# A change to a kernel

A Trainium2 kernel in raw Bass. Each change is traced through the code before it is run; then its result is given, and at the end why.

## The inputs

From the reference program:

~~~python
D_MODEL = 1024
BATCH = 1
SEQ = 512
DEPTH = 2
ROPE_THETA = 10000.0
QBLOCK = 128
NORM_EPS = 1e-6
NEG_INF = -1e30
MLA_HEADS = 8
MLA_Q_LORA = 384
MLA_KV_LORA = 256
MLA_NOPE = 64
MLA_ROPE = 32
MLA_V = 64
SWA_HEADS = 8
SWA_KV_HEADS = 2
SWA_HD = 64
SWA_WINDOW = 128
DIFF_HEADS = 4
DIFF_HD = 64
FOX_HEADS = 8
FOX_HD = 64
FORGET_BIAS_MEAN = 3.0
EVEN_WIDTH = MLA_HEADS * MLA_V + SWA_HEADS * SWA_HD
ODD_WIDTH = DIFF_HEADS * 2 * DIFF_HD + FOX_HEADS * FOX_HD
EVEN_SPLITS = [MLA_Q_LORA, MLA_KV_LORA, MLA_ROPE, SWA_HEADS * SWA_HD,
               SWA_KV_HEADS * SWA_HD, SWA_KV_HEADS * SWA_HD, EVEN_WIDTH]
ODD_SPLITS = [DIFF_HEADS * 2 * DIFF_HD, DIFF_HEADS * 2 * DIFF_HD, DIFF_HEADS * 2 * DIFF_HD,
              FOX_HEADS * FOX_HD, FOX_HEADS * FOX_HD, FOX_HEADS * FOX_HD, FOX_HEADS, ODD_WIDTH]
EVEN_IN = sum(EVEN_SPLITS)
ODD_IN = sum(ODD_SPLITS)
N_MIXERS = 2
CONV_WIDTH = 31
HGRN_HEADS = 8
HGRN_DK = D_MODEL // HGRN_HEADS
CHUNK = 64
D_FF = 4 * D_MODEL
def setup_inputs(seed=0):
    out = dict(first_inputs(seed))
    for name, value in second_inputs(seed + 1).items():
        if name != "x":
            out[name + "_2"] = value
    return out
def setup_inputs(seed=0):
    import zlib
    import numpy as np
    out = dict(_drawn_inputs(seed))
    spreads = {}
    factors = {'b_ada': 2.865,
     'g_pre': 4.902,
     'g_post': 6.233,
     'ev_q_norm': 8.0,
     'ev_kv_norm': 8.0,
     'ev_sinks': 8.0,
     'od_subln': 34.402,
     'norm1_g_2': 4.009,
     'ada_b_2': 2.728,
     'conv_dw_b_2': 21.962,
     'conv_ln_g_2': 5.139,
     'conv_ln_b_2': 43.147,
     'hgrn_lb_logits_2': 8.0,
     'hgrn_gn_g_2': 6.204,
     'norm2_g_2': 4.842}
    for name, (base, spread) in spreads.items():
        noise = np.random.default_rng([zlib.crc32(name.encode()), seed]).standard_normal(out[name].shape)
        drawn = base * np.exp(spread * noise) if base else spread * noise
        out[name] = __import__('jax').numpy.asarray(drawn.astype(out[name].dtype))
    for name, factor in factors.items():
        out[name] = (out[name] * factor).astype(out[name].dtype)
    return out
~~~

## The kernel

This version passes the check below. Parts that the changes do not touch are left out, as marked.

~~~python
import numpy as np
import concourse.bass as bass
from concourse import mybir
from contextlib import ExitStack
F32, F32R, BF16, U8 = mybir.dt.float32, mybir.dt.float32r, mybir.dt.bfloat16, mybir.dt.uint8
ALU, ACT, AX = mybir.AluOpType, mybir.ActivationFunctionType, mybir.AxisListType
P, S, D = 128, 512, 1024
C = D // P
NT = S // P
RING = 4
RAW_RING = 3
# ... lines 12 to 18 stand in the diff
TAPS = 31
# ... lines 20 to 22 left out
    at, where = 0, {}
# ... lines 24 to 27 left out
VECTORS, NV = columns([
# ... lines 29 to 32 left out
TABLES, NTAB = columns([("ident", P), ("ones", P), ("perm64", P), ("perm96", P), ("causal", P),
# ... lines 34 to 38 left out
        at, n = TABLES[name]
# ... lines 40 to 53 left out
    for name, dim, rows in (("64", 64, np.arange(P)), ("96", 32, np.arange(64, 96))):
# ... lines 55 to 80 left out
        at, n = VECTORS[name]
# ... lines 82 to 99 left out
def weight_tiles(I):
# ... lines 101 to 107 left out
    for rows in (slice(512, 1024), slice(0, 512)):
# ... lines 109 to 128 left out
    for n, t in enumerate(out):
# ... lines 130 to 136 stand in the diff
    return np.ascontiguousarray(np.broadcast_to(np.stack([I["c"][0], I["c_2"][0]])[None], (P, 2, D)))
N_TILES = 20 + 16 + 16 + 33 + 8 + 24 + 64 + 48 + 64
N_ADA = 144
PARTITION_END = 229344
class Signal:
    def __init__(self, sem):
        self.sem, self.total = sem, 0
    def take(self, n):
        m = Mark(self.sem, self.total)
        self.total += n
        return m
class Mark:
    def __init__(self, sem, base):
        self.sem, self.base = sem, base
    def at(self, k, less=0):
        return k + (self.base - less)
def build(nc, x_in, vec_in, tab_in, mask_in, w_in, ada_in, cond_in, out, upto=99):
    ctx = ExitStack()
    with ctx:
        sems = {}
        free_places = {"a_split": 2, "glu": 2}
        def signal(name):
            if name not in sems:
                sems[name] = Signal(ctx.enter_context(nc.semaphore(name)))
                sems[name].total = free_places.get(name, 0)
            return sems[name]
        def sb(name, shape, dt=F32):
            return ctx.enter_context(nc.sbuf_tensor(name, shape, dt))
        XT = sb("xT", [P, C, S])
        hh_at = (nc.sbuf_base + 31) // 32 * 32
        hl_at = hh_at + 4 * C * S
        HH, HL = sb("h_hi", [P, C, S], F32R), sb("h_lo", [P, C, S], F32R)
        assert nc.sbuf_base == hl_at + 4 * C * S
        RAW = sb("w_raw", [P, RAW_RING, D])
        WH, WL = sb("w_hi", [P, RING, D], F32R), sb("w_lo", [P, RING, D], F32R)
        ADA = sb("ada_raw", [P, ADA_RING, D])
        VEC, TAB = sb("vectors", [P, NV]), sb("tables", [P, NTAB])
        MASKS = sb("level_masks", [P, 2, len(LEVELS), P], U8)
        MOD, MODRAW = sb("mod", [P, N_ADA]), sb("mod_sums", [P, N_ADA])
        COND = sb("cond", [P, D])
        GAIN = sb("gains", [P, 64])
# ... lines 178 to 183 left out
        def view(kb, shape, size=None):
            n = int(np.prod(shape))
            a = AR[:, int(kb * 256):int(kb * 256) + n]
            if len(shape) == 1:
                return a
            names = "abcd"[:len(shape)]
            return a.rearrange(f"p ({' '.join(names)}) -> p {' '.join(names)}", **{names[i]: shape[i] for i in range(len(shape))})
        def place_at(name, offset, shape, dt=F32):
            return nc.alloc_sbuf_tensor_at(name, shape, dt, offset=offset)
        bank = [ctx.enter_context(nc.psum_tensor(f"bank{i}", [P, S], F32)) for i in range(8)]
        def vec(name, i=0, n=1):
            at, _ = VECTORS[name]
            return VEC[:, at + i:at + i + n]
        def tab(name, rows=slice(0, P), c0=0, n=None):
# ... lines 198 to 201 left out
        arrived = [ctx.enter_context(nc.semaphore(f"w_arrived{i}")) for i in range(RAW_RING)]
# ... lines 203 to 208 stand in the diff
        w_lo_ready = ctx.enter_context(nc.semaphore("w_lo_ready"))
        tile_done = ctx.enter_context(nc.semaphore("tile_done"))
        ada_summed = ctx.enter_context(nc.semaphore("ada_summed"))
        out_sent = ctx.enter_context(nc.semaphore("out_sent"))
        class Own:
            def __init__(self, name):
                self.sem, self.n = ctx.enter_context(nc.semaphore(name)), 0
# ... lines 216 to 219 left out
        def split_hi(eng, n):
            slot, raw, w = n % RING, n % RAW_RING, tile_width[n]
            eng.wait_ge(arrived[raw], 16 * (n // RAW_RING) + 16)
            eng.wait_ge(tile_done, n + 1)
            nc.scalar.activation(WH[:, slot, 0:w], RAW[:, raw, 0:w], ACT.Copy).then_inc(w_hi_ready, 1)
# ... lines 225 to 231 stand in the diff
        tile_width = []
        bank_read = {}
        def free_bank(pe, mark):
            if mark:
                pe.wait_ge(*mark)
        ada_given = [ADA_FIRST]
        def ada_next(tiles):
            places = {}
            for t in tiles:
                if ada_given[0] < N_ADA:
                    places[t] = (ada_given[0],)
                    ada_given[0] += 1
            return places
        class Stage:
# ... lines 246 to 248 left out
            def dve(self, e): pass
            def pool(self, e): pass
            def pe_step(self, e, i): self.pe(e)
            def act_step(self, e, i): self.act(e)
# ... lines 253 to 260 stand in the diff
                next_tile[0] += count
                tile_width.extend([K * M] * count)
                if isinstance(chunks, Mark):
                    chunks = [after(chunks, k) for k in range(K)]
# ... lines 265 to 271 left out
            def matmuls(self, t, ks):
                slot, o = (self.n0 + t) % RING, bank[self.banks[t]][0:self.M, :]
                for k in ks:
                    cols = slice(k * self.M, (k + 1) * self.M)
                    nc.tensor.matmul(o, WH[:, slot, cols], self.hi(k), start=(k == 0), stop=False)
# ... lines 277 to 289 stand in the diff
                for k in range(p * self.K // self.parts, (p + 1) * self.K // self.parts):
                    if self.chunks and t == 0 and self.chunks[k]:
                        pe.wait_ge(self.chunks[k].sem, self.chunks[k].at(1))
                    last = self.matmuls(t, (k,))
                if p == self.parts - 1:
                    last.then_inc(tile_done, 1)
            def evacuate(self, eng, t):
# ... lines 297 to 303 stand in the diff
                    if self.parts == 1:
                        self.evacuate(act, t)
# ... lines 306 to 312 stand in the diff
                    t = t - 1 if p == 1 or t == self.count else -1
# ... lines 314 to 321 left out
        class Interleaved(Project):
            def pe_part(self, pe, t, part):
                n = self.n0 + t
                if part == 0:
                    pe.wait_ge(w_lo_ready, n + 1 + RING)
                    free_bank(pe, self.before[t])
                last = self.matmuls(t, range(part * self.K // 4, (part + 1) * self.K // 4))
                if part == 3:
                    last.then_inc(tile_done, 1)
# ... lines 331 to 336 left out
        def plain_evac(dst, at, func=ACT.Copy, rows=slice(0, P)):
            place = dst if callable(dst) else lambda k: dst[:, k, :]
            def evac(eng, b, t, j, half, free):
                nc.scalar.activation(place(t + at)[rows, :], b[rows, :], func).then_inc(free.sem, 1)
# ... lines 341 to 358 stand in the diff
            slot = place % ADA_RING
            if a == 48:
                dve.wait_ge(cond_ready.sem, cond_ready.at(2))
            dve.wait_ge(ada_arrived[slot], 16 * (place // ADA_RING + 1))
            nc.vector.tensor_tensor_reduce(ADA[:, slot, :], ADA[:, slot, :], COND[:], 1.0, 0.0, ALU.mult, ALU.add,
                                           MODRAW[:, a:a + 1]).then_inc(ada_summed, 1)
        class ModBias(Stage):
            def __init__(self, first, end):
                self.first, self.end, self.read = first, end, signal("mod_ready").take(1)
            def dve(self, dve):
                dve.wait_ge(ada_summed, self.end)
                n = self.end - self.first
                nc.vector.tensor_tensor(MOD[:, self.first:self.end], MODRAW[:, self.first:self.end], vec("b_ada0", self.first, n), ALU.add).then_inc(self.read.sem, 1)
                dve.wait_ge(self.read.sem, self.read.at(1))
        def norm_scratch(kb):
            return view(kb, (2, S)), view(kb + 4, (2, S)), view(kb + 8, (2, S)), view(kb + 12, (S,)), view(kb + 14, (S,))
        class Norm(Stage):
# ... lines 376 to 437 left out
            def dve_step(self, dve, i):
# ... lines 439 to 472 left out
                if k >= 1:
# ... lines 474 to 476 left out
                    if self.func or not self.bias:
                        h = self.h if self.func else self.t
                        nc.vector.tensor_tensor(lo, h[:, j % 2, :], hi.bitcast(F32), ALU.subtract).then_inc(self.split.sem, 1)
                    else:
                        nc.vector.scalar_tensor_tensor(lo, self.t[:, j % 2, :], self.bias(j), hi.bitcast(F32), ALU.add, ALU.subtract).then_inc(self.split.sem, 1)
        schedule = []
        def run(s):
            for i in range(s.steps):
# ... lines 485 to 492 stand in the diff
                if self._act: self._act(e)
            def dve(self, e):
                if self._dve: self._dve(e)
        cond_ready = signal("cond_ready").take(2)
        consts_ready = signal("consts_ready").take(4)
# ... lines 498 to 520 stand in the diff
        class Tokens(Stage):
            def __init__(self, items, ready=(), banks=(6, 7)):
# ... lines 523 to 585 left out
            def __init__(self, items, on="pool"):
                self.items, self.on, self.steps = items, on, len(items)
                self.copied = signal("keys_copied_" + on).take(len(items))
# ... lines 589 to 757 left out
            def __init__(self, place):
                self.place = place
            def take(self, dve, g, read):
                nc.vector.tensor_copy(self.place(g), bank[7][:]).then_inc(read.sem, 1)
        class Gated:
            def __init__(self, n, gates, tmp, hi, lo, gated):
                self.gates, self.tmp, self.hi, self.lo, self.gated = gates, tmp, hi, lo, gated
                self.done = signal("out_split").take(n)
            def take(self, dve, g, read):
                dve.wait_ge(self.gated.sem, self.gated.at(g + 1))
                if g:
                    dve.wait_ge(self.done.sem, self.done.at(g))
                nc.vector.scalar_tensor_tensor(self.tmp[:], bank[7][:], 0.5, self.gates(g), ALU.mult, ALU.mult).then_inc(read.sem, 1)
                dve.wait_ge(read.sem, read.at(g + 1))
# ... lines 772 to 775 left out
        def weave(*tracks):
            order = []
            for n, (stage, start, every, *span) in enumerate(tracks):
                first, end = span or (0, stage.steps)
                order += [(start + every * (i - first), n, i, stage) for i in range(first, end)]
            for _, _, i, stage in sorted(order, key=lambda o: o[:3]):
                schedule.append((stage, i))
        def gate_gain(l):
            ready = signal("gains").take(1)
            def dve(d):
                nc.vector.tensor_tensor(GAIN[:, 8:16], MOD[:, 24 * l + 16:24 * l + 24], vec("g_post", 8 * l, 8), ALU.mult).then_inc(ready.sem, 1)
                d.wait_ge(ready.sem, ready.at(1))
# ... lines 788 to 791 left out
            def dve(d):
                nc.vector.scalar_tensor_tensor(GAIN[:, 0:8], MOD[:, at + 8:at + 16], 1.0, vec("g_pre", 8 * l, 8), ALU.add, ALU.mult).then_inc(ready.sem, 1)
                d.wait_ge(ready.sem, ready.at(1))
# ... lines 795 to 797 left out
        class GateProject(Project):
            def __init__(self, count, K, M, hi, lo, place, **more):
                self.place, self.turned_on = place, signal("gate_tanh").take(count)
                Project.__init__(self, count, K, M, hi, lo, [], self.times, evac_engine="dve", **more)
            def times(self, dve, b, t, j, half, free):
                dve.wait_ge(self.turned_on.sem, self.turned_on.at(t + 1))
                nc.vector.scalar_tensor_tensor(self.place(t), self.place(t), 1.0, b[:], ALU.add, ALU.mult).then_inc(free.sem, 1)
            def act_step(self, act, i):
                Project.act_step(self, act, i)
                t, p = i // self.parts, i % self.parts
                if t and (p == 1 or t == self.count):
# ... lines 809 to 821 stand in the diff
                      ready=[(after(a1.free, 3), 2)], sums=7)
            tv = Tokens([(Z[:, SV, :], 0, P, VS, after(a1.free, SV))], banks=(6,))
            whole = slice(0, P)
# ... lines 825 to 831 stand in the diff
            swa_out = Gated(4, lambda g: G[:, 4 + g, :], tmp, lambda g: SH[:, g, :], lambda g: SL[:, g, :], gates.free)
            swa = Attention([([(Z[64 * (h % 2):64 * (h % 2) + 64, SQ + h // 2, :], Z[64 * (h % 2):64 * (h % 2) + 64, SV - h // 4, :])],
# ... lines 834 to 840 stand in the diff
            low = slice(64, 96)
            r1 = Rope([(Z[low, KR, :], low, None)] + [(Q[low, h, :], low, after(pq.free, h)) for h in range(8)], "perm96", "cos96", "sin96",
# ... lines 843 to 849 left out
            mla_out = Gated(4, lambda g: G[:, g, :], tmp, lambda g: HH[:, g, :], lambda g: HL[:, g, :], after(gates.free, 4))
            mla = Attention([([(Q[0:96, h, :], KV[0:96, h, :])], (lambda j, h=h: VM[:, j, h, :])) for h in range(8)], 96.0 ** -0.5,
                            mla_out, E, PT, ready=[(swa_out.done, 4)], made={h: (after(r1.roped, h + 1), after(spread.copied, h)) for h in range(8)})
# ... lines 853 to 861 stand in the diff
            return (np0.t_ready, C)
        xready = even_layer()
        class HeadNorm(Stage):
            def __init__(self, items, gates, hi, lo, scale, sq, tmp, sums, ready, gated, free):
# ... lines 866 to 924 left out
        class Split(Stage):
            def __init__(self, src, n, hi, lo, ready):
                self.src, self.n, self.hi, self.lo, self.ready = src, n, hi, lo, ready
                self.high, self.split = signal("o_hi").take(n), signal("o_split").take(n)
# ... lines 929 to 933 left out
            def dve(self, dve):
                for k in range(self.n):
                    dve.wait_ge(self.high.sem, self.high.at(k + 1))
                    nc.vector.tensor_tensor(self.lo[:, k, :], self.src[:, k, :], self.hi[:, k, :].bitcast(F32), ALU.subtract).then_inc(self.split.sem, 1)
        final, final_src = xready, XT[:]
        lam_init = 0.8 - 0.6 * float(np.exp(-0.3))
        def odd_layer(xready):
            mod_gain(1)
            n1 = run(Norm(XT, C, lambda k: GAIN[:, k:k + 1], lambda k: MOD[:, 24 + k:25 + k], HH, HL, 0, ready=[xready]))
# ... lines 943 to 949 stand in the diff
            u, mn, NF, products = Z[0:8, FF, :], view(4, (S,))[0:8, :], view(82, (S,))[0:8, :], view(6, (2, 64))
# ... lines 951 to 958 left out
                step(1, nc.vector.tensor_scalar(u, u, vec("forget")[0:8, :], None, ALU.add))
# ... lines 960 to 971 left out
            def forget_act(a):
# ... lines 973 to 976 left out
                a.wait_ge(fg.sem, fg.at(6))
# ... lines 978 to 984 stand in the diff
                             ready=[(fg, 11), (r1.roped, 8), (tv.copied, 4)], lam=lamcol, dv=P)
            a2 = Project(12, C, P, HH, HL, [], plain_evac(Z, FQ), ada=ada_next(range(12)), banks=(0, 1, 2), parts=4)
# ... lines 987 to 995 left out
                            made={2 * g: (after(a2.free, g), after(a2.free, 4 + g), after(tf.copied, g)) for g in range(4)})
# ... lines 997 to 1002 stand in the diff
            ol = lambda k: HL[:, k, :] if k < 4 else FL[:, k - 4, :]
            yp = run(Project(8, C, P, oh, ol, [(hn.split, 4)], plain_evac(Y, 0), chunks=[None] * 4 + [after(fox_out.done, k) for k in range(4)], ada=ada_next(range(8))))
# ... lines 1005 to 1018 stand in the diff
                g = MOD[:, bass.ds(t + gate_at, 1)]
                nc.vector.scalar_tensor_tensor(x, b[:], g, x, ALU.mult, ALU.add).then_inc(free.sem, 1)
# ... lines 1021 to 1026 stand in the diff
                squared, a_hi, a_split = signal("a_squared").take(8), signal("a_hi").take(8), signal("a_split").take(8)
                relued = signal("relued").take(8)
                def evac(eng, b, t, j, half, free, squared=squared, a_split=a_split, relued=relued):
                    eng.wait_ge(a_split.sem, a_split.at(t, less=1))
                    nc.scalar.activation(R2[:, j % 2, :], b[:], ACT.Relu).then_inc(free.sem, 1)
                    eng.wait_ge(free.sem, free.at(t, less=-1))
                    nc.scalar.activation(A2[:, j % 2, :], R2[:, j % 2, :], ACT.Square).then_inc(squared.sem, 1)
                def work(eng, t, j, half, squared=squared, a_hi=a_hi, a_split=a_split):
                    eng.wait_ge(squared.sem, squared.at(t, less=-1))
                    nc.vector.tensor_copy(AH[:, bass.ds(t, 1), :].rearrange("p a s -> p (a s)"), A2[:, j % 2, :]).then_inc(a_hi.sem, 1)
# ... lines 1037 to 1052 stand in the diff
            padded = signal("u_padded").take(2)
# ... lines 1054 to 1066 left out
            def conv_work(eng, t, j, half):
# ... lines 1068 to 1074 left out
                eng.wait_ge(glu.sem, glu.at(c, less=-1))
                at, _ = VECTORS["dw_w"]
                bat, _ = VECTORS["dw_b"]
                nc.vector.tensor_scalar(y, u[:, 0:S], VEC[:, bass.ds(c * TAPS + at, 1)], VEC[:, bass.ds(c + bat, 1)], ALU.mult, ALU.add).then_inc(taps.sem, 1)
                for tap in range(1, TAPS):
# ... lines 1080 to 1089 stand in the diff
                self.h, self.buf, self.projected, self.woven = h, buf, projected, woven
                self.gated, self.mixed, self.logged = signal("gate_sigmoid").take(2), signal("gate_mixed").take(2), signal("gate_logged").take(2)
                self.kmul = signal("k_scaled").take(2)
            def act(self, act):
                B, K, Q, GF = (self.buf[k] for k in "B K Q GF".split())
# ... lines 1095 to 1114 left out
                    nc.vector.tensor_scalar(self.buf["K"][:, d, :], self.buf["K"][:, d, :], om, None, ALU.mult).then_inc(self.kmul.sem, 1)
# ... lines 1116 to 1120 left out
            def __init__(self, head, SQ, R, T):
                self.head, self.SQ, self.R, self.T = head, SQ, R, T
                self.squared, self.summed, self.rooted, self.applied = (signal(k).take(1) for k in ("o_squared", "o_square_summed", "o_square_read", "o_applied"))
                self.scaled = signal("o_rstd").take(1)
# ... lines 1125 to 1139 left out
        class HgrnHead(Stage):
# ... lines 1141 to 1222 left out
            def dve(self, dve):
                def order3(a, c):
                    return a.rearrange("p (b c) -> p b c", c=c)
                for d in range(2):
                    B = self.B[:, d, :]
# ... lines 1228 to 1292 left out
        def lower_bounds():
# ... lines 1294 to 1316 left out
                nc.scalar.activation(STAT[:, 64:80], STAT[:, 64:80], ACT.Exp).then_inc(s2.sem, 1)
# ... lines 1318 to 1324 stand in the diff
                          E2=view(43, (S,)), AX=view(45, (6 * P,)), VT=view(48, (NT, P)), OS=view(50, (S,)), ET=STAT[:, 90:94])
            T, SQ, R = view(52, (S,)), view(54, (S,)), view(56, (S,))
            OH = view(60, (8, S))
            def head_buffers(h):
                at = 14 * (h % 2)
                return dict(shared, Q=view(at, (S,)), K=view(at + 2, (2, S)), B=view(at + 6, (2, S)), VF=view(at + 10, (S,)), GF=view(at + 12, (S,)))
            def head_evac(buf):
                places = [buf["Q"], buf["B"][:, 0, :], buf["B"][:, 1, :], buf["VF"], buf["GF"]]
# ... lines 1333 to 1339 stand in the diff
                gates = run(Gates(h, buf, pj.free, woven))
# ... lines 1341 to 1347 left out
                tv = run(Tokens([(buf["VF"], 0, P, buf["VT"], None)], ready=ready, banks=(6,)))
                woven = Interleaved(5, C, P, HH, HL, [], head_evac(head_buffers(h + 1))) if h < 7 else None
                head = run(HgrnHead(h, buf, gates, tv, last_norm, woven))
                pj = woven
            run(Do(dve=head.add_directions))
            norm = run(HgrnNorm(head, SQ, R, T))
# ... lines 1354 to 1360 stand in the diff
        if upto >= 3:
# ... lines 1362 to 1374 left out
        @block.sync
        def _(sp):
            def weight(n):
                raw = n % RAW_RING
                sp.wait_ge(w_lo_ready, RING + 1 + n - RAW_RING)
                sp.dma_start(RAW[:, raw, 0:tile_width[n]], w_in[n, :, 0:tile_width[n]]).then_inc(arrived[raw], 16)
            def modulation(a):
                place = a - ADA_FIRST
                slot = place % ADA_RING
                if place >= ADA_RING:
# ... lines 1385 to 1395 stand in the diff
            assert order == list(range(ADA_FIRST, N_ADA))
# ... lines 1397 to 1403 stand in the diff
                    sp.dma_start(COND[:], cond_in[:, 1, :]).then_inc(cond_in_sbuf, 16)
                if a is not None and a + ADA_RING < N_ADA:
                    modulation(a + ADA_RING)
            sp.wait_ge(final[0].sem, final[0].at(final[1]))
            sp.dma_start(out.rearrange("(c p) s -> p c s", p=P), final_src).then_inc(out_sent, 16)
            sp.wait_ge(out_sent, 16)
        @block.tensor
        def _(pe):
            pe.sem_inc(tile_done, RING)
            for name, places in free_places.items():
                if name in sems:
                    pe.sem_inc(sems[name].sem, places)
# ... lines 1416 to 1418 left out
        def _(act):
            for s, i in schedule:
                s.act_step(act, i)
        @block.vector
        def _(dve):
            dve.sem_inc(w_lo_ready, RING)
            for s, i in schedule:
                s.dve_step(dve, i)
        @block.gpsimd
        def _(pool):
# ... lines 1429 to 1433 left out
    I = {k: np.ascontiguousarray(v) for k, v in inputs.items()}
# ... lines 1435 to 1450 left out
~~~

## The check

Each version is built for the chip and then run in the instruction-level simulator with its race detector on. The run must end, and the outputs must be finite and agree with the reference within bounds. A version can fail by a data race, a semaphore race, a deadlock, NaN or inf, wrong values, a read of memory that it has not written, or a refusal by the build. The simulator fills memory that was never written with NaN and refuses most reads of bytes that still belong to an earlier tile.

## Change 1, to the kernel above

~~~diff
--- before.py
+++ after.py
@@ -12,7 +12,6 @@
 AHEAD = RING - 1
 ADA_RING = 2
 ADA_FIRST = 16
-MOD_LATE = 89
 EPS = 1e-6
 MASKED = -1e30
 LEVELS = (64, 32, 16, 8, 4, 2, 1)
@@ -130,7 +129,8 @@
         full[n, :, :t.shape[1]] = t
     return full
 def ada_tiles(I):
-    out = [I["w_ada"][l][:, 128 * j:128 * j + 128].T for l in (0, 1) for j in range(24)]
+    first = [j for k in range(C) for j in (k, C + k)] + list(range(2 * C, 24))
+    out = [I["w_ada"][l][:, 128 * j:128 * j + 128].T for l in (0, 1) for j in (first if l == 0 else range(24))]
     out += [I["ada_w_2"][l][:, 128 * j:128 * j + 128].T for l in (0, 1) for j in range(48)]
     return np.ascontiguousarray(np.stack(out))
 def cond_rows(I):
@@ -203,6 +203,8 @@
         ada_arrived = [ctx.enter_context(nc.semaphore(f"ada_arrived{i}")) for i in range(ADA_RING)]
         first_ada = [ctx.enter_context(nc.semaphore(f"first_ada{i}")) for i in range(ADA_FIRST // 2)]
         cond_in_sbuf = ctx.enter_context(nc.semaphore("cond_in_sbuf"))
+        x_here = Mark(ctx.enter_context(nc.semaphore("x_here")), 0)
+        ones_here = Mark(ctx.enter_context(nc.semaphore("ones_here")), 0)
         vectors_in = ctx.enter_context(nc.semaphore("vectors_in"))
         inputs_in = ctx.enter_context(nc.semaphore("inputs_in"))
         w_hi_ready = ctx.enter_context(nc.semaphore("w_hi_ready"))
@@ -225,7 +227,7 @@
         def split_lo(eng, n):
             slot, raw, w = n % RING, n % RAW_RING, tile_width[n]
             eng.wait_ge(w_hi_ready, n + 1)
-            nc.vector.tensor_tensor(WL[:, slot, 0:w], RAW[:, raw, 0:w], WH[:, slot, 0:w].bitcast(F32), ALU.subtract).then_inc(w_lo_ready, 1)
+            eng.tensor_tensor(WL[:, slot, 0:w], RAW[:, raw, 0:w], WH[:, slot, 0:w].bitcast(F32), ALU.subtract).then_inc(w_lo_ready, 1)
         def after(mark, k):
             return Mark(mark.sem, mark.base + k)
         next_tile = [0]
@@ -253,8 +255,9 @@
             def dve_step(self, e, i): self.dve(e)
             def pool_step(self, e, i): self.pool(e)
         class Project(Stage):
-            def __init__(self, count, K, M, hi, lo, ready, evac, evac_engine="act", dve_work=None, chunks=None, ada=None, banks=(0, 1, 2, 3), parts=1):
-                self.ada, self.parts, self.steps = ada or {}, parts, count * parts + (1 if parts > 1 else 0)
+            def __init__(self, count, K, M, hi, lo, ready, evac, evac_engine="act", dve_work=None, chunks=None, ada=None, banks=(0, 1, 2, 3), parts=1, outer=1):
+                self.ada, self.parts, self.outer = ada or {}, parts, outer
+                self.steps = count * parts + (1 if parts > 1 else 0) - (outer - 1)
                 self.n0, self.count, self.K, self.M = next_tile[0], count, K, M
                 self.hi = hi if callable(hi) else lambda k: hi[:, k, :]
                 self.lo = lo if callable(lo) else lambda k: lo[:, k, :]
@@ -277,13 +280,30 @@
                     nc.tensor.matmul(o, WH[:, slot, cols], self.lo(k), start=False, stop=False)
                     last = nc.tensor.matmul(o, WL[:, slot, cols], self.hi(k), start=False, stop=(k == self.K - 1))
                 return last
+            def place_of(self, i):
+                t, p = i // self.parts, i % self.parts
+                return (t + self.outer - 1 if i else 0), p
+            def first_tiles(self, pe):
+                for k in range(self.K):
+                    for t in range(self.outer):
+                        if k == 0:
+                            pe.wait_ge(w_lo_ready, self.n0 + t + 1 + RING)
+                            free_bank(pe, self.before[t])
+                        if t == 0 and self.chunks[k]:
+                            pe.wait_ge(self.chunks[k].sem, self.chunks[k].at(1))
+                        last = self.matmuls(t, (k,))
+                        if k == self.K - 1:
+                            last.then_inc(tile_done, 1)
             def pe_step(self, pe, i):
-                t, p = i // self.parts, i % self.parts
+                t, p = self.place_of(i)
                 if t == self.count:
                     return
                 if i == 0:
                     for m, k in self.ready:
                         pe.wait_ge(m.sem, m.at(k))
+                    if self.outer > 1:
+                        self.first_tiles(pe)
+                        return
                 if p == 0:
                     pe.wait_ge(w_lo_ready, self.n0 + t + 1 + RING)
                     free_bank(pe, self.before[t])
@@ -297,7 +317,10 @@
                 eng.wait_ge(tile_done, self.n0 + t + 1 + RING)
                 self.evac(eng, bank[self.banks[t]], t, t % RING, t // 2, self.free)
             def act_step(self, act, i):
-                t, p = i // self.parts, i % self.parts
+                t, p = self.place_of(i)
+                for t in range(self.outer) if i == 0 else (t,):
+                    self.act_tile(act, t, p)
+            def act_tile(self, act, t, p):
                 if t < self.count and p == 0 and self.n0 + t + AHEAD < N_TILES:
                     split_hi(act, self.n0 + t + AHEAD)
                 if self.who == "act":
@@ -306,7 +329,10 @@
                     elif t and (p == 1 or t == self.count):
                         self.evacuate(act, t - 1)
             def dve_step(self, dve, i):
-                t, p = i // self.parts, i % self.parts
+                t, p = self.place_of(i)
+                for t in range(self.outer) if i == 0 else (t,):
+                    self.dve_tile(dve, t, p)
+            def dve_tile(self, dve, t, p):
                 if t < self.count and p == min(1, self.parts - 1) and self.n0 + t + AHEAD < N_TILES:
                     split_lo(dve, self.n0 + t + AHEAD)
                 if self.parts > 1:
@@ -341,18 +367,23 @@
             return evac
         class FirstAda(Stage):
             def __init__(self):
-                self.read = signal("mod_ready").take(1)
-            def dve(self, dve):
-                dve.wait_ge(cond_ready.sem, cond_ready.at(1))
-                dve.wait_ge(vectors_in, 16)
-                for t in range(ADA_FIRST):
-                    if t % 2 == 0:
-                        dve.wait_ge(first_ada[t // 2], 16)
+                self.steps = C
+                self.read = signal("mod_ready").take(C)
+                self.gained = signal("gains").take(C)
+            def dve_step(self, dve, k):
+                if k == 0:
+                    dve.wait_ge(cond_ready.sem, cond_ready.at(1))
+                    dve.wait_ge(vectors_in, 16)
+                dve.wait_ge(first_ada[k], 16)
+                for part in range(2):
+                    t, to = 2 * k + part, C * part + k
                     nc.vector.tensor_tensor_reduce(first_tiles[:, t, :], first_tiles[:, t, :], COND[:], 1.0, 0.0, ALU.mult, ALU.add,
-                                                   MODRAW[:, t:t + 1]).then_inc(ada_summed, 1)
-                dve.wait_ge(ada_summed, ADA_FIRST)
-                nc.vector.tensor_tensor(MOD[:, 0:ADA_FIRST], MODRAW[:, 0:ADA_FIRST], vec("b_ada0", 0, ADA_FIRST), ALU.add).then_inc(self.read.sem, 1)
-                dve.wait_ge(self.read.sem, self.read.at(1))
+                                                   MODRAW[:, to:to + 1]).then_inc(ada_summed, 1)
+                dve.wait_ge(ada_summed, 2 * k + 2)
+                nc.vector.tensor_tensor(MOD[:, k:C + k + 1:C], MODRAW[:, k:C + k + 1:C], vec("b_ada0", k, C + 1)[:, ::C], ALU.add).then_inc(self.read.sem, 1)
+                dve.wait_ge(self.read.sem, self.read.at(k + 1))
+                nc.vector.tensor_scalar(GAIN[:, k:k + 1], MOD[:, C + k:C + k + 1], 1.0, vec("g_pre", k), ALU.add, ALU.mult).then_inc(self.gained.sem, 1)
+                dve.wait_ge(self.gained.sem, self.gained.at(k + 1))
         first_tiles = view(0, (ADA_FIRST, D))
         def ada_tile(dve, a):
             place = a - ADA_FIRST
@@ -485,8 +516,10 @@
                 schedule.append((s, i))
             return s
         class Do(Stage):
-            def __init__(self, pe=None, act=None, dve=None):
-                self._pe, self._act, self._dve = pe, act, dve
+            def __init__(self, pe=None, act=None, dve=None, pool=None):
+                self._pe, self._act, self._dve, self._pool = pe, act, dve, pool
+            def pool(self, e):
+                if self._pool: self._pool(e)
             def pe(self, e):
                 if self._pe: self._pe(e)
             def act(self, e):
@@ -498,23 +531,21 @@
         def setup_act(act):
             act.wait_ge(cond_in_sbuf, 16)
             nc.scalar.activation(COND[:], COND[:], ACT.Silu).then_inc(cond_ready.sem, 1)
-            act.wait_ge(vectors_in, 16)
-            act.wait_ge(inputs_in, 48)
+        def first_hi(act):
             for n in range(AHEAD):
                 split_hi(act, n)
+        def first_lo(pool):
+            for n in range(AHEAD):
+                split_lo(pool, n)
         def setup_dve(dve):
-            dve.wait_ge(vectors_in, 16)
-            dve.wait_ge(inputs_in, 48)
+            dve.wait_ge(inputs_in, 32)
             for i, name in enumerate(("ident", "causal", "before")):
                 nc.vector.tensor_copy(BM[:, i, :], tab(name)).then_inc(consts_ready.sem, 1)
             nc.vector.tensor_copy(MASKS[:].rearrange("p a b c -> p (a b c)"), view(64, (2 * len(LEVELS) * P,))).then_inc(consts_ready.sem, 1)
-            for n in range(AHEAD):
-                split_lo(dve, n)
         def constants_pe(pe):
-            pe.wait_ge(inputs_in, 48)
+            pe.wait_ge(inputs_in, 32)
             pe.wait_ge(consts_ready.sem, consts_ready.at(4))
-        run(FirstAda())
-        run(Do(None, setup_act, setup_dve))
+        run(Do(None, setup_act))
         def second_cond_act(act):
             act.wait_ge(cond_in_sbuf, 32)
             nc.scalar.activation(COND[:], COND[:], ACT.Silu).then_inc(cond_ready.sem, 1)
@@ -809,13 +840,13 @@
                     act.wait_ge(tile_done, self.n0 + t + RING)
                     nc.scalar.activation(self.place(t - 1), bank[self.banks[t - 1]][:], ACT.Tanh, scale=0.5).then_inc(self.turned_on.sem, 1)
         def even_layer():
-            run(Do(pe=constants_pe))
-            mod_gain(0)
-            n1 = run(Norm(XT, C, lambda k: GAIN[:, k:k + 1], lambda k: MOD[:, k:k + 1], HH, HL, 0))
+            n1 = Norm(XT, C, lambda k: GAIN[:, k:k + 1], lambda k: MOD[:, k:k + 1], HH, HL, 0,
+                      scratch=(view(72, (2, S)), view(76, (2, S)), None, view(80, (S,)), None), ready=[(x_here, 16), (ones_here, 16)])
+            weave((n1, -1, 0.1, 0, C), (FirstAda(), 0, 1), (n1, 1.5, 1, C, C + 1), (Do(act=first_hi, pool=first_lo), 1.6, 1), (n1, 2.6, 0.75, C + 1, 2 * C + 2))
             G, Q, KV, Z = view(0, (8, S)), view(16, (8, S)), view(32, (8, S)), view(48, (12, S))
             VM, VS, tmp = view(72, (NT, 8, 64)), view(80, (NT, P)), view(82, (S,))
             KR, SK, SV, SQ = 5, 6, 7, 8
-            a1 = Project(12, C, P, HH, HL, [], plain_evac(Z, 0), chunks=n1.split, ada=ada_next(range(12)))
+            a1 = Project(12, C, P, HH, HL, [], plain_evac(Z, 0), chunks=n1.split, ada=ada_next(range(12)), outer=3)
             nq = Norm(Z[:, 0:3, :], 3, lambda k: vec("q_norm", k), None, HH, HL, 0, scratch=(view(16, (2, S)), view(20, (2, S)), None, view(28, (S,)), None),
                       ready=[(a1.free, 3)], sums=6)
             nk = Norm(Z[:, 3:5, :], 2, lambda k: vec("kv_norm", k), None, HH, HL, 4, scratch=(view(24, (2, S)), view(72, (2, S)), None, view(30, (S,)), None),
@@ -825,7 +856,7 @@
             r2 = Rope([(Z[:, z, :], whole, after(a1.free, z)) for z in (SK, SQ, SQ + 1, SQ + 2, SQ + 3)], "perm64", "cos64", "sin64", view(44, (S,)), view(46, (S,)))
             keys = Copies([(Z[0:64, SV, :], Z[0:64, SK, :], (r2.roped, tv.copied)), (Z[64:128, SV, :], Z[0:64, SK, :], ()),
                            (Z[0:64, SK, :], Z[64:128, SK, :], ())], on="dve")
-            weave((a1, 0, 1), (nq, 3.2, 1, 0, 4), (nk, 6.4, 1, 0, 3), (r2, 7.3, 1, 0, 1), (tv, 8.4, 1), (keys, 8.5, 0.1), (r2, 9.3, 1, 1, 5))
+            weave((a1, 2, 1), (Do(constants_pe, None, setup_dve), 3.1, 1), (nq, 3.2, 1, 0, 4), (nk, 6.4, 1, 0, 3), (r2, 7.3, 1, 0, 1), (tv, 8.4, 1), (keys, 8.5, 0.1), (r2, 9.3, 1, 1, 5))
             SH, SL = place_at("swa_hi", arena_offset + 8 * 1024, [P, 4, S], F32R), place_at("swa_lo", arena_offset + 64 * 1024, [P, 4, S], F32R)
             late = lambda r: view(32 + 2 * r, (S,))
             gates = GateProject(8, C, P, HH, HL, lambda t: G[:, (t + 4) % 8, :], parts=4, ada=ada_next(range(8)))
@@ -834,7 +865,7 @@
                               (lambda j, h=h: VS[:, j, 64 * (h // 4):64 * (h // 4) + 64])) for h in range(8)], 64.0 ** -0.5,
                             swa_out, [late(r) for r in range(4)], [late(4), late(5)], ready=[(keys.copied, 3)], window=True, sink=True,
                             made={2 * g: (after(r2.roped, 1 + g),) for g in range(4)})
-            pq = Project(8, 3, 96, HH, HL, [(nq.split, 3)], plain_evac(Q, 0, rows=slice(0, 96)))
+            pq = Project(8, 3, 96, HH, HL, [(nq.split, 3)], plain_evac(Q, 0, rows=slice(0, 96)), ada=ada_next(range(0, 8, 2)))
             weave((swa, 0, 1), (gates, 0.3, 0.6), (nq, 20.4, 0.5, 4, 8), (nk, 22.4, 0.5, 3, 6), (pq, 24.6, 1))
             E, PT = [view(48 + 2 * r, (S,)) for r in range(4)], [view(56, (S,)), view(80, (S,))]
             pk = Project(8, 2, P, HH[:, 4:6, :], HL[:, 4:6, :], [(nk.split, 2)], plain_evac(KV, 0), banks=(0, 1))
@@ -853,9 +884,8 @@
             weave((mla, 0, 1), (pk, -5, 2), (r1, -3.8, 0.8, 0, 2), (tm, -3.5, 4), (spread, -2.2, 4), (r1, 1.2, 4, 2, 9), (y1, 11.3, 1.4))
             def add(eng, b, t, j, half, free):
                 nc.vector.tensor_tensor(Y(t), b[:], Y(t), ALU.add).then_inc(free.sem, 1)
-            y2 = run(Project(8, 4, P, HH, HL, [], add, evac_engine="dve", chunks=mla_out.done, ada=ada_next(range(8))))
-            run(ModBias(16, 48))
-            run(Do(act=second_cond_act))
+            y2 = run(Project(8, 4, P, HH, HL, [], add, evac_engine="dve", chunks=mla_out.done))
+            run(ModBias(16, 44))
             gate_gain(0)
             np0 = run(Norm(Y, C, lambda k: GAIN[:, 8 + k:9 + k], None, None, None, 0, ready=[(y2.free, 8)],
                            out=lambda k: XT[:, k, :], add=lambda k: XT[:, k, :]))
@@ -943,7 +973,7 @@
             G, Z = view(0, (8, S)), view(16, (25, S))
             DQ, DK, FF, DV, FQ, FK, FV = 0, 4, 8, 9, 13, 17, 21
             DVT, FVT = view(66, (NT, 4 * P)), view(74, (NT, 4 * P))
-            a1 = Project(13, C, P, HH, HL, [], plain_evac(Z, 0), chunks=n1.split, ada=ada_next(range(13)))
+            a1 = Project(13, C, P, HH, HL, [], plain_evac(Z, 0), chunks=n1.split, ada=ada_next((0, 1, 2, 3, 7, 8, 9, 10, 11, 12)), outer=3)
             whole = slice(0, P)
             r1 = Rope([(Z[:, i, :], whole, after(a1.free, i)) for i in range(8)], "perm64", "cos64", "sin64", view(0, (S,)), view(2, (S,)))
             tv = Tokens([(Z[:, DV + i, :], 0, P, DVT[:, :, i * P:(i + 1) * P], after(a1.free, DV + i)) for i in range(4)])
@@ -978,7 +1008,7 @@
                 nc.scalar.activation(STAT[:, 42:44], STAT[:, 40:42], ACT.Exp).then_inc(fa.sem, 1)
             signal("forget_steps").total = fg.base + 11
             forget = Do(None, forget_act, forget_dve)
-            weave((a1, 0, 1), (r1, 1.3, 1), (forget, 9.5, 1), (tv, 10.4, 1))
+            weave((a1, 2, 1), (Do(act=second_cond_act), 4.9, 1), (r1, 2.3, 1), (forget, 9.5, 1), (tv, 10.4, 1))
             E, PT = [view(2 * r, (S,)) for r in range(6)], [view(12, (S,)), view(14, (S,))]
             diff = Attention([([(Z[64 * m:64 * m + 64, DQ + h, :], Z[64 * m:64 * m + 64, DK + h, :]) for m in range(2)],
                                (lambda j, h=h: DVT[:, j, h * P:(h + 1) * P])) for h in range(4)], 64.0 ** -0.5, Keep(lambda h: Z[:, DV + h, :]), E, PT,
@@ -997,6 +1027,7 @@
             hn = HeadNorm([(Z[:, DV + h, :], vec("subln")) for h in range(4)], lambda h: G[:, h, :], lambda h: HH[:, h, :], lambda h: HL[:, h, :],
                           0.5 * (1.0 - lam_init), [view(66, (S,)), view(68, (S,))], view(70, (S,)), 3, (diff.out_read, 1), after(gates.free, 4), gates.n0 + 8 + RING)
             weave((fox, 0, 1), (gates, 0.2, 0.85), (hn, 2.4, 1, 0, 4), (hn, 6.4, 1, 4, 5), (hn, 8.4, 1, 5, 9), (hn, 29.4, 1, 9, 13))
+            run(ModBias(44, 48))
             gate_gain(1)
             Y = view(50, (8, S))
             oh = lambda k: HH[:, k, :] if k < 4 else FH[:, k - 4, :]
@@ -1005,14 +1036,13 @@
             np0 = run(Norm(Y, C, lambda k: GAIN[:, 8 + k:9 + k], None, None, None, 0, ready=[(yp.free, 8)],
                            out=lambda k: XT[:, k, :], add=lambda k: XT[:, k, :]))
             return (np0.t_ready, C)
-        def mod_gain2(l):
-            at = 48 + 48 * l
-            ready = signal("gains").take(2)
+        def mod_gain2(l, second):
+            at, to, norm = 48 + 48 * l + 24 * second, 16 + 8 * second, ("norm1", "norm2")[second]
+            ready = signal("gains").take(1)
             def dve(d):
-                nc.vector.scalar_tensor_tensor(GAIN[:, 16:24], MOD[:, at + 8:at + 16], 1.0, vec("norm1", 8 * l, 8), ALU.add, ALU.mult).then_inc(ready.sem, 1)
-                nc.vector.scalar_tensor_tensor(GAIN[:, 24:32], MOD[:, at + 32:at + 40], 1.0, vec("norm2", 8 * l, 8), ALU.add, ALU.mult).then_inc(ready.sem, 1)
-                d.wait_ge(ready.sem, ready.at(2))
-            run(Do(None, lambda a: a.wait_ge(ready.sem, ready.at(2)), dve))
+                nc.vector.scalar_tensor_tensor(GAIN[:, to:to + 8], MOD[:, at + 8:at + 16], 1.0, vec(norm, 8 * l, 8), ALU.add, ALU.mult).then_inc(ready.sem, 1)
+                d.wait_ge(ready.sem, ready.at(1))
+            run(Do(None, lambda a: a.wait_ge(ready.sem, ready.at(1)), dve))
         def residual(gate_at):
             def evac(eng, b, t, j, half, free):
                 x = XT[:, bass.ds(t, 1), :].rearrange("p a s -> p (a s)")
@@ -1021,6 +1051,9 @@
             return evac
         def mlp(l, xr):
             at = 48 + 48 * l
+            if l == 0:
+                run(ModBias(82, 90))
+            mod_gain2(l, 1)
             n2 = run(Norm(XT, C, lambda k: GAIN[:, 24 + k:25 + k], lambda k: MOD[:, at + 24 + k:at + 25 + k], HH, HL, 0, ready=[xr]))
             R2, A2 = view(0, (2, S)), view(4, (2, S))
             for g in range(4):
@@ -1037,16 +1070,16 @@
                     eng.wait_ge(a_hi.sem, a_hi.at(t, less=-1))
                     nc.vector.tensor_tensor(AL[:, bass.ds(t, 1), :].rearrange("p a s -> p (a s)"), A2[:, j % 2, :],
                                             AH[:, bass.ds(t, 1), :].rearrange("p a s -> p (a s)").bitcast(F32), ALU.subtract).then_inc(a_split.sem, 1)
-                run(Project(8, C, P, HH, HL, [], evac, dve_work=work, chunks=n2.split if g == 0 else None, ada=ada_next(range(8))))
+                run(Project(8, C, P, HH, HL, [], evac, dve_work=work, chunks=n2.split if g == 0 else None, ada=ada_next(range(8)), outer=3 if g == 0 else 1))
                 if l == 0 and g == 0:
-                    run(ModBias(MOD_LATE, 96))
+                    run(ModBias(90, 96))
                 p2 = run(Project(8, C, P, AH, AL, [], residual(at + 40), evac_engine="dve", chunks=a_split, ada=ada_next(range(7))))
             return (p2.free, 8)
         AH = nc.alloc_sbuf_tensor_at("a_hi_t", [P, 8, S], F32R, offset=arena_offset + 48 * 1024)
         AL = nc.alloc_sbuf_tensor_at("a_lo_t", [P, 8, S], F32R, offset=arena_offset + 64 * 1024)
         def conv_layer(xready):
-            run(ModBias(48, MOD_LATE))
-            mod_gain2(0)
+            run(ModBias(48, 82))
+            mod_gain2(0, 0)
             n1 = run(Norm(XT, C, lambda k: GAIN[:, 16 + k:17 + k], lambda k: MOD[:, 48 + k:49 + k], HH, HL, 0, ready=[xready]))
             W = S + 2 * PAD
             U, Y, SG = view(0, (8, W)), view(18, (8, S)), view(36, (2, S))
@@ -1080,10 +1113,10 @@
                     eng.wait_ge(taps.sem, taps.at(c * TAPS, less=-tap))
                     nc.vector.scalar_tensor_tensor(y, u[:, tap:tap + S], VEC[:, bass.ds(c * TAPS + (at + tap), 1)], y, ALU.mult, ALU.add).then_inc(taps.sem, 1)
                 eng.wait_ge(taps.sem, taps.at(c * TAPS, less=-TAPS))
-            pc = Project(16, C, P, HH, HL, [], conv_evac, dve_work=conv_work, chunks=n1.split)
+            pc = Project(16, C, P, HH, HL, [], conv_evac, dve_work=conv_work, chunks=n1.split, outer=2)
             run(pc)
             ln = run(Norm(Y, C, lambda k: vec("ln_g", k), lambda k: vec("ln_b", k), HH, HL, 0, scratch_kb=0, ready=[(taps, 8 * TAPS)], func=ACT.Silu, layer=True))
-            pr = run(Project(8, C, P, HH, HL, [], residual(48 + 16), evac_engine="dve", chunks=ln.split))
+            pr = run(Project(8, C, P, HH, HL, [], residual(48 + 16), evac_engine="dve", chunks=ln.split, ada=ada_next(range(8)), outer=3))
             return (pr.free, 8)
         class Gates(Stage):
             def __init__(self, h, buf, projected, woven):
@@ -1318,7 +1351,7 @@
             run(Do(None, act, dve))
         def hgrn(xr):
             run(ModBias(96, N_ADA))
-            mod_gain2(1)
+            mod_gain2(1, 0)
             lower_bounds()
             n1 = run(Norm(XT, C, lambda k: GAIN[:, 16 + k:17 + k], lambda k: MOD[:, 96 + k:97 + k], HH, HL, 0, ready=[xr]))
             shared = dict(A=view(28, (S,)), DX=view(30, (2, S)), X=view(34, (2, S)), QS=view(38, (6 * P,)), KE=view(41, (S,)),
@@ -1333,7 +1366,7 @@
                 def evac(eng, b, t, j, half, free):
                     nc.scalar.activation(places[t], b[:], ACT.Copy).then_inc(free.sem, 1)
                 return evac
-            pj = run(Project(5, C, P, HH, HL, [], head_evac(head_buffers(0)), chunks=n1.split))
+            pj = run(Project(5, C, P, HH, HL, [], head_evac(head_buffers(0)), chunks=n1.split, outer=3))
             woven, head, norm = None, None, None
             for h in range(8):
                 buf = head_buffers(h)
@@ -1354,7 +1387,7 @@
             run(Do(dve=lambda dve: norm.apply(dve, OH[:, 7, :], vec("gn", 7), head_buffers(7)["GF"])))
             last = (norm.applied, 1)
             so = run(Split(OH, C, HH, HL, ready=[last]))
-            pr = run(Project(8, C, P, HH, HL, [], residual(96 + 16), evac_engine="dve", chunks=so.split))
+            pr = run(Project(8, C, P, HH, HL, [], residual(96 + 16), evac_engine="dve", chunks=so.split, outer=3))
             return (pr.free, 8)
         if upto >= 2:
             final = xready = odd_layer(xready)
@@ -1385,11 +1418,14 @@
                     sp.wait_ge(ada_summed, a - ADA_RING + 1)
                 sp.dma_start(ADA[:, slot, :], ada_in[a, :, :]).then_inc(ada_arrived[slot], 16)
             sp.dma_start(COND[:], cond_in[:, 0, :]).then_inc(cond_in_sbuf, 16)
+            sp.dma_start(XT[:], x_in.rearrange("(c p) s -> p c s", p=P)).then_inc(x_here.sem, 16)
+            sp.dma_start(VEC[:], vec_in).then_inc(vectors_in, 16)
+            sp.dma_start(TAB[:, 0:2 * P], tab_in[:, 0:2 * P]).then_inc(ones_here.sem, 16)
             for g in range(ADA_FIRST // 2):
                 sp.dma_start(first_tiles[:, 2 * g:2 * g + 2, :], ada_in[2 * g:2 * g + 2, :, :].rearrange("a p m -> p a m")).then_inc(first_ada[g], 16)
-            sp.dma_start(VEC[:], vec_in).then_inc(vectors_in, 16)
-            sp.dma_start(XT[:], x_in.rearrange("(c p) s -> p c s", p=P)).then_inc(inputs_in, 16)
-            sp.dma_start(TAB[:], tab_in).then_inc(inputs_in, 16)
+                if 2 <= g < 2 + RAW_RING:
+                    weight(g - 2)
+            sp.dma_start(TAB[:, 2 * P:], tab_in[:, 2 * P:]).then_inc(inputs_in, 16)
             sp.dma_start(view(64, (2 * len(LEVELS) * P,)), mask_in).then_inc(inputs_in, 16)
             ada_behind = {s.n0 + t: a for s, i in schedule if i == 0 and isinstance(s, Project) for t, tiles in s.ada.items() for a in tiles}
             order = [ada_behind[n] for n in sorted(ada_behind)]
@@ -1397,7 +1433,8 @@
             for a in range(ADA_FIRST, ADA_FIRST + ADA_RING):
                 modulation(a)
             for n in range(N_TILES):
-                weight(n)
+                if n >= RAW_RING:
+                    weight(n)
                 a = ada_behind.get(n - RING)
                 if a == 47:
                     sp.wait_ge(ada_summed, 48)
~~~

### Trace

1. The diff, hunk by hunk.
- `MOD_LATE` goes; `ada_tiles` reorders the first 16 tiles to (k, 8+k) pairs.
- `x_here` and `ones_here` are new semaphores; `inputs_in` now totals 32.
- `split_lo` issues on `eng`.
- `Project` gains `outer`, `place_of`, `first_tiles`, `act_tile`, `dve_tile`.
- `FirstAda` becomes 8 steps writing MODRAW, MOD and GAIN.
- `Do` gains `pool`. `first_hi` and `first_lo` replace the splits in the setup functions.
- `even_layer` weaves the norm with `FirstAda`, with scratch at kb 72, 76, 80; a1 has `outer=3`.
- The ada tiles are redistributed, and the ModBias bounds become 44, 48, 82, 90, 96.
- `second_cond_act` moves into the odd weave; `mod_gain2` is split in two.
- Several projects take `outer` 2 or 3.
- SP reorders its loads and issues weights 0 to 2 inside the ada loop.

2. FirstAda indices. At k=0: t=0,1, to=0,8. At k=3: t=6,7, to=3,11. At k=7: t=14,15, to=7,15. The host order is (k, C+k), so tile 2k+part holds column 8·part+k. `MODRAW[:, k:C+k+1:C]` gives columns k and k+8. `vec("b_ada0", k, C + 1)[:, ::C]` gives 2 of 9 columns, the same pair. The wait `2 * k + 2` counts both sums. The values match.

3. Does the norm read GAIN before it is written? n1 step 9+k sits at 2.6+0.75k and FirstAda step k at k. For k=0 that is 2.6 against 0, for k=3 4.85 against 3, for k=7 7.85 against 7. DVE executes step k first and waits on `self.gained.at(k + 1)`. A DVE result issued later and handed to ACT carries MOD[:, k] with it. The norm's own handoff lines are left out.

4. Arena overlap. `first_tiles` is 16·1024 floats, kb 0 to 64. Masks are 1792 floats, kb 64 to 71. Norm scratch covers 72–76, 76–80, 80–82, all disjoint. Z starts at 48, so evacuating tile 0 overwrites row 12 of `first_tiles`. That evacuation waits for tile 0, which waits for chunk 7 of `n1.split`, after FirstAda step 7 on DVE. Z tile 8 lies on the masks. PE passes `constants_pe` at 3.1 before tile 4 (step i=2 at 4), so `consts_ready` precedes tile 8. The overlap is ordered.

5. Removed waits. ACT loses `vectors_in` and `inputs_in`. DVE still waits `vectors_in` in FirstAda and `inputs_in` 32 in `setup_dve`; PE waits 32 at 3.1. Rope starts from Z tile SK=6, whose tile_done follows PE's wait, so its table reads are covered even through ACT. `ones` lies in the first 2P columns, under `ones_here`, given to the norm as ready.

6. `outer=3` on a1. PE step 0 needs w_lo for tiles 0, 1, 2, which the preceding AHEAD=3 splits supply. ACT step 0 does split_hi(n0+3), evacuates tile 0, then split_hi(n0+4), which needs tile 0 done. PE needs none of these new splits for its first three tiles, so no cycle forms. Steps are 12−2=10: i=0 covers 0 to 2, i=1 is tile 3, i=9 is tile 11. Banks 0, 1, 2 are distinct.

7. Ada totals. Previously 16+12+8+8 gives 44 against a ModBias bound of 48, so 4 more lie in left-out lines. Now 16+12+8+4+4=44. The odd layer previously went 48+13 to 89, so 28 elsewhere; now 44+10+28=82. Conv's pr adds 8 for 90; mlp adds 8 for 98, at least 96. All bounds are met.

8. Second condition. Index 47 lies behind odd tile 3, and SP waits `ada_summed` 48 after issuing weight n0+7. DVE sums 47 at time 3 and needs split n0+6 only. ACT at 4.9 waits for COND after split_hi(n0+7), whose weight is already issued. Index 48 is at tile 7, after that. No deadlock appears.

9. Now `w_lo_ready`. Its increments are `dve.sem_inc(w_lo_ready, RING)`, then Pool from `first_lo` for tiles 0, 1, 2 (P0, P1, P2), then DVE for tile 3 on (D3, ...). Does DVE's +4 precede P0? `weight(0)` waits RING+1+0−3=2, which only the +4 can meet, and P0 needs that DMA through ACT. That part closes.

10. Is D3 ordered after P1 and P2? D3 is `split_lo(3)` in a1's dve step 0, behind `eng.wait_ge(w_hi_ready, n + 1)` = 4. The fourth w_hi is ACT's split_hi(3), waiting `arrived[0]` 32 and `tile_done` 4. The latter is PE's initial RING. `arrived[0]` 32 is weight(3), which waits `w_lo_ready` 4+1+3−3=5, that is P0. So the chain reaches P0 and stops: P1 and P2 wait only for w_hi 2 and 3 and sit on another engine's queue.

11. What can that reach? `weight(4)` waits 6, meant as 4+P0+P1, but 4+P0+D3 also gives 6. It then overwrites RAW slot 1, which P1 may still read. PE's wait for tile 2 is 7, meant as 4+P0+P1+P2, and 4+P0+P1+D3 meets it too, with WL slot 2 unwritten. Each wait identifies a tile by a count that two unordered producers share.

12. Could something else order DVE after Pool? PE's a1 waits come later and DVE does not wait for a1's tiles before D3. The norm steps before a1 might have Pool work that DVE waits for, which would follow `first_lo` in Pool's queue. The norm's lines are mostly left out. The printed dve lines show the lo split on DVE and nothing of Pool. In the previous code all increments after the initial +4 came from DVE in queue order, so the count was unambiguous.

13. Legality of the moved operation: tensor_tensor on Pool with SBUF operands only, no PSUM. The Trainium skill's SBUF page shows DVE and GpSimd contending for the shared port, which costs time and gives no order between them.

14. Weighing. The indices, arena, ada counts, `outer` and condition reload trace clean. The one open fault is `w_lo_ready`, incremented by Pool for tiles 1 and 2 and by DVE for tile 3 with nothing printed ordering them, while SP and PE wait on the shared count. On likely timings Pool finishes long before, so values would come out right. The forecast is that the race detector will report the semaphore, unless left-out norm lines order Pool before DVE.

Verdict before the run: it fails with a semaphore race (chance of passing: 36 in 100).

### Result

The version failed with a semaphore race.

~~~text
SemaphoreRace: DVE (I-14570) increments semaphore 119:w_lo_ready from 7 to 8 and is not ordered after SP (I-85)'s wait for it >= 6, which can be met by Pool (I-19820) (incremented it to 6) and also by this update: on hardware the wait may pass after either.
~~~

## Trying a fix

Steps 10 and 11 found it: SP's wait for 6 is `weight(4)`'s, Pool's increment to 6 is P1, and DVE's from 7 to 8 is D3. DVE must wait for 7, which is 4+P0+P1+P2, before `split_lo(3)`; Pool keeps its splits.

~~~diff
--- before.py
+++ after.py
@@ -227,4 +227,6 @@
         def split_lo(eng, n):
             slot, raw, w = n % RING, n % RAW_RING, tile_width[n]
+            if n == AHEAD:
+                eng.wait_ge(w_lo_ready, RING + AHEAD)
             eng.wait_ge(w_hi_ready, n + 1)
             eng.tensor_tensor(WL[:, slot, 0:w], RAW[:, raw, 0:w], WH[:, slot, 0:w].bitcast(F32), ALU.subtract).then_inc(w_lo_ready, 1)
~~~

Only tile 3 meets `n == AHEAD`, on DVE, and only Pool's three increments can complete the count 7. D3 and all later ones then follow P0 to P2, so SP's and PE's early waits are unambiguous. Pool needs weights 0 to 2 and their high parts, none of which needs D3, so no cycle forms. A second fault in the wide rearrangement, hidden by the early stop, remains the main risk. Chance of passing: 77 in 100.

The patched version passed the check.

The run confirms that the race reported on `w_lo_ready` is gone and that no second fault shows in the check; the patched version was not run on a chip. The patch cures the fault. It gives up the overlap of DVE's `split_lo(3)` with Pool's splits of tiles 1 and 2, and the overlap of any later DVE work queued behind that wait with those splits. The same wait could stand in a DVE part of the `Do` that holds `first_lo`, but there it would also hold back `FirstAda` steps.

## Why change 1 failed

Where the increments each add 1, as the splits' do here, one that a wait did not count is safe only when it is ordered after the wait or after the increments that the wait counted. The message names an increment, D3, that may also meet the wait for 6, and P1, which that wait counts, is on another engine. By the Trainium skill's overview page the engines run in parallel and synchronize only through semaphores, so the two queues give no order between D3 and P1. Before the change, every increment came from DVE's queue.

On a chip, an early pass would let weight 4 overwrite RAW slot 1 under Pool's read. Pool has probably finished long before, so harm is possible but not run.

The trace in hindsight. The forecast before the run was right. Steps 10 and 11 decided it, and both hold. The result settles step 12's doubt: nothing in the left-out norm lines orders DVE's increment after that wait or after the increments that it counts. The patched version passed, so neither `outer`, the arena overlap nor the ada totals of steps 4, 6 and 7 hid a fault that the check finds. Step 7 inferred 4 tiles from left-out lines; of its 28, the printed `a2` and `yp` give 12 and 8, and only 8 are inferred. Step 14's timing remark is a guess.

To carry over. When some of a counting semaphore's increments move to another engine, take each wait and each increment that it does not count, and look for an order that puts that increment after the wait or after the increments that the wait counts. If there is neither, and each increment adds 1 as here, the threshold no longer identifies which tile is ready.
